# A change to a kernel

A Trainium2 kernel in Tile for eight cores. Each change is traced through the code before it is run; then its result is given, and at the end why.

## The inputs

From the reference program:

~~~python
D_MODEL = 1024
BATCH = 1
SEQ = 256
DEPTH = 1
DEC_BATCH = 1
DEC_SEQ = 1024
PAST_LEN = 128
N_META = 16
ATTN_WIDTH = D_MODEL // 2
POOL_WIDTH = D_MODEL // 2
MIX_WIDTH = ATTN_WIDTH + POOL_WIDTH
N_ATTN_HEADS = 4
ATTN_DV = ATTN_WIDTH // N_ATTN_HEADS
ATTN_DQK = ATTN_DV // 2
QK_COLS = N_ATTN_HEADS * 2 * ATTN_DQK
POOL_WINDOWS = (2, 4, 8, 16)
N_POOL_GROUPS = len(POOL_WINDOWS)
POOL_GROUP = POOL_WIDTH // N_POOL_GROUPS
IN_COLS = 2 * QK_COLS + ATTN_WIDTH + POOL_WIDTH
D_FF = 2816
N_BUCKETS = 32
MAX_DISTANCE = 128
Q_BLOCK = 128
EPS = 1e-6
kernel_name = "hymba_diffattn_pool_macaron_encoder"
_drawn_inputs = setup_float32
def setup_float32(seed: int = 0) -> dict:
    key = jax.random.key(0)
    ks = jax.random.split(key, 32)
    f32 = jnp.float32
    def nrm(k, shape, scale):
        return jax.random.normal(k, shape, f32) * scale
    def gain(k, shape):
        return 1.0 + 0.02 * jax.random.normal(k, shape, f32)
    return {
        "x_prompt": nrm(ks[0], (BATCH, SEQ, D_MODEL), 1.0),
        "x_sample": nrm(ks[1], (DEC_BATCH, DEC_SEQ, D_MODEL), 1.0),
        "meta_tokens": nrm(ks[2], (N_META, D_MODEL), 1.0),
        "rel_bias_table": nrm(ks[3], (N_BUCKETS, N_ATTN_HEADS), 0.5),
        "norm_ffn1": gain(ks[4], (DEPTH, D_MODEL)),
        "ffn1_w_gate": nrm(ks[5], (DEPTH, D_MODEL, D_FF), D_MODEL ** -0.5),
        "ffn1_w_up": nrm(ks[6], (DEPTH, D_MODEL, D_FF), D_MODEL ** -0.5),
        "ffn1_w_down": nrm(ks[7], (DEPTH, D_FF, D_MODEL), D_FF ** -0.5),
        "norm_mix": gain(ks[8], (DEPTH, D_MODEL)),
        "w_in": nrm(ks[9], (DEPTH, D_MODEL, IN_COLS), D_MODEL ** -0.5),
        "lambda_q1": nrm(ks[10], (DEPTH, ATTN_DQK), 0.1),
        "lambda_k1": nrm(ks[11], (DEPTH, ATTN_DQK), 0.1),
        "lambda_q2": nrm(ks[12], (DEPTH, ATTN_DQK), 0.1),
        "lambda_k2": nrm(ks[13], (DEPTH, ATTN_DQK), 0.1),
        "subln_gain": gain(ks[14], (DEPTH, ATTN_DV)),
        "pool_w": nrm(ks[15], (DEPTH, N_POOL_GROUPS, POOL_GROUP, POOL_GROUP), POOL_GROUP ** -0.5),
        "pool_scale": 1.0 + 0.1 * jax.random.normal(ks[16], (DEPTH, POOL_WIDTH), f32),
        "w_out": nrm(ks[17], (DEPTH, MIX_WIDTH, D_MODEL), MIX_WIDTH ** -0.5),
        "norm_ffn2": gain(ks[18], (DEPTH, D_MODEL)),
        "ffn2_w_gate": nrm(ks[19], (DEPTH, D_MODEL, D_FF), D_MODEL ** -0.5),
        "ffn2_w_up": nrm(ks[20], (DEPTH, D_MODEL, D_FF), D_MODEL ** -0.5),
        "ffn2_w_down": nrm(ks[21], (DEPTH, D_FF, D_MODEL), D_FF ** -0.5),
        "norm_final": gain(ks[22], (D_MODEL,)),
    }
def setup_float32(seed=0):
    import zlib
    import numpy as np
    out = dict(_drawn_inputs(seed))
    spreads = {}
    factors = {'norm_ffn1': 5.617,
     'norm_mix': 2.991,
     'lambda_q1': 200.0,
     'subln_gain': 119.135,
     'norm_ffn2': 25.93,
     'norm_final': 22.502,
     'lambda_q2': 64.0,
     'lambda_k2': 33.496,
     'pool_scale': 7.147}
    for name, (base, spread) in spreads.items():
        noise = np.random.default_rng([zlib.crc32(name.encode()), seed]).standard_normal(out[name].shape)
        drawn = base * np.exp(spread * noise) if base else spread * noise
        out[name] = __import__('jax').numpy.asarray(drawn.astype(out[name].dtype))
    for name, factor in factors.items():
        out[name] = (out[name] * factor).astype(out[name].dtype)
    return out
def setup_inputs():
    return {k: jnp.asarray(v).astype(jnp.bfloat16) for k, v in setup_float32(0).items()}
~~~

## The kernel

This version passes the check below. Parts that the changes do not touch are left out, as marked.

~~~python
import math
import numpy as np
import concourse.bass as bass
import concourse.tile as tile
from concourse import mybir
from concourse.replica_groups import get_hbm_peer
BF = mybir.dt.bfloat16
FH = mybir.dt.float16
F32 = mybir.dt.float32
AF = mybir.ActivationFunctionType
ALU = mybir.AluOpType
PSUM = bass.MemoryType.PSUM
# ... lines 13 to 17 left out
NR = 162
NQ = 160
# ... lines 20 to 41 left out
def _counts():
    out = np.zeros((8, 4, NQ), np.float32)
    for r in range(8):
        for g, w in enumerate((2, 4, 8, 16)):
            for base, n, length, lo in ((16 + 128 * r, 128, 1040, 0), (16 + 32 * r, 32, 272, 128)):
                pos = base + np.arange(n)
                c = np.clip(pos + w // 2, 0, length) - np.clip(pos - w // 2, 0, length)
                out[r, g, lo:lo + n] = 1.0 / c
    return out.reshape(8, 4 * NQ)
def kernel(tc, ins, outs):
    nc = tc.nc
    act, dve, pe, pool, sp = nc.scalar, nc.vector, nc.tensor, nc.gpsimd, nc.sync
    DOWN = 0.5 / MSCALE
    with tc.tile_pool(name="const", bufs=1) as cp, tc.tile_pool(name="gu", bufs=8) as gup, tc.tile_pool(
        name="dn", bufs=4
    ) as dnp, tc.tile_pool(name="work", bufs=1) as wk, tc.tile_pool(name="rot", bufs=2) as rot:
        xs = wk.tile([128, 2, 1024], BF, name="xs", tag="hall")
# ... lines 59 to 69 stand in the diff
            ld = sp.dma_start(out=t[:, :, 0:n], in_=ins[nm][0].rearrange("(k p) f -> p k f", p=128)[:, :, c * 256:c * 256 + n])
            return t, ld
        def load_gu(pref, c, n=256):
            return [load_w(pref + nm, c, n) for nm in ("_w_gate", "_w_up")]
        def load_dn2(c):
            t = dnp.tile([128, 22, 256], BF, name="wd", tag="wd")
            ld = sp.dma_start(out=t[:], in_=ins["ffn2_w_down"][0].rearrange("(f p) d -> p f d", p=128)[:, :, c * 256:(c + 1) * 256])
            return t, ld
        gu1 = [load_gu("ffn1", c) for c in range(4)]
        idb = cp.tile([128, 128], BF, name="idb")
# ... lines 80 to 82 left out
        par_p = pid % 2
# ... lines 84 to 87 left out
        ones = cp.tile([128, 128], BF, name="ones")
# ... lines 89 to 93 left out
        G1, G2, G3, G4, GS, GP = 0, 8, 16, 24, 32, 33
        vec2 = cp.tile([30, 128], BF, name="vec2")
        o = 0
        for name, n in (("norm_mix", 8), ("norm_ffn2", 8), ("norm_final", 8), ("subln_gain", 1), ("pool_scale", 4)):
            src = ins[name][:] if len(ins[name].shape) == 1 else ins[name][0]
# ... lines 99 to 102 left out
        tab = cp.tile([32, 4], BF, name="tab")
        pool.dma_start(out=tab[:], in_=ins["rel_bias_table"][:, :])
        oh = wk.tile([32, 1472], BF, name="oh", tag="recv")
        pool.dma_start(out=oh[:, 0:1168], in_=oneh[:, bass.ds(pid * (-128) + 896, 1168)])
        pool.dma_start(out=oh[:, 1168:1472], in_=oneh[:, bass.ds(pid * (-32) + 992, 304)])
        lamv = cp.tile([128, 4, 64], BF, name="lamv")
        for i, nm in enumerate(("lambda_q1", "lambda_k1", "lambda_q2", "lambda_k2")):
            pool.dma_start(out=lamv[:, i, :], in_=ins[nm][:, :].to_broadcast([128, 64]))
        rc = cp.tile([128, 4, NQ], F32, name="rc")
# ... lines 112 to 117 stand in the diff
            lg = wk.tile([128, n], F32, name="lg" + name, tag="rm")
            act.activation(lg[:], pss, AF.Ln, bias=epsc[:], scale=1.0 / 1024)
            rs = wk.tile([128, n], F32, name="rs" + name, tag="rs")
            ex = act.activation(rs[:], lg[:], AF.Exp, scale=-0.5)
            rm = wk.tile([128, n], F32, name="rm" + name, tag="rm")
            dve.tensor_scalar(out=rm[:], in0=rs[:], scalar1=MSCALE, scalar2=None, op0=ALU.mult)
            return rs, rm, ex
        def ffn_up(src, n, chunks, stats, emit_m, pp, fp, ko=range(8)):
            f = 0
            scales = None
            last = None
            for (wg, wu), cols in chunks:
                for j in range(cols // 128):
# ... lines 131 to 140 left out
                    last = act.activation(sg[:], t1[:], AF.Silu)
# ... lines 142 to 144 left out
            with tc.issue_after(last.ins):
                act.preload_act_table_set(LNEXP)
        N2 = 2 * NR
        xT = wk.tile([128, 8, 2, NR], BF, name="xT", tag="big0")
        xg = wk.tile([128, 8, N2], FH, name="xg", tag="big1")
        sqx = wk.tile([128, 8, N2], BF, name="sqx", tag="h1")
        m = wk.tile([128, 11, 2, NR], FH, name="m", tag="m")
# ... lines 152 to 158 stand in the diff
        dve.tensor_copy(gv[:, 0:8], pv[:, 0:8])
        pp_cm = tc.tile_pool(name="psg1", bufs=4, space=PSUM)
        pp = pp_cm.__enter__()
        f1_cm = tc.tile_pool(name="f1", bufs=2)
        f1 = f1_cm.__enter__()
        with tc.tile_pool(name="ps0", bufs=3, space=PSUM) as pt_:
            pts = []
            for k0, k1 in ((0, 3), (3, 6), (6, 8)):
                pt = pt_.tile([128, 3, 2, NR], BF, name="pt")
# ... lines 168 to 175 left out
            def stats1():
# ... lines 177 to 179 left out
                rs, rm, ex = rms_scale(pss[:], N2, "1")
# ... lines 181 to 183 left out
            def side_work():
                pv2 = psl.tile([128, 38], BF, name="pv2", tag="pl")
                pe.transpose(pv2[:, 0:29], vec2[0:29, :], idb[0:29, 0:29])
                dve.tensor_copy(gv[:, 8:37], pv2[:, 0:29])
                dve.tensor_scalar(out=gs8[:], in0=gv[:, GS:GS + 1], scalar1=0.8, scalar2=None, op0=ALU.mult)
                lsb = wk.tile([4, 1472], BF, name="lsb", tag="xch")
                for i in range(0, 1472, 512):
                    n = min(512, 1472 - i)
                    pl = psl.tile([128, 512], F32, name="pl")
                    pe.matmul(pl[0:4, 0:n], lhsT=tab[:], rhs=oh[:, i:i + n], start=True, stop=True)
                    dve.tensor_copy(lsb[:, i:i + n], pl[0:4, 0:n])
                lineS = nc.dram_tensor("bias_line_s", [4, 1168], BF)
# ... lines 196 to 204 stand in the diff
            epso = cp.tile([128, 1], F32, name="epso")
            def lambda_work():
                lp = cp.tile([128, 2, 64], F32, name="lp")
                lsum = cp.tile([128, 2], F32, name="lsum")
                lam = cp.tile([128, 3], F32, name="lam")
                dve.tensor_tensor(out=lp[:], in0=lamv[:, 0::2, :], in1=lamv[:, 1::2, :], op=ALU.mult)
                dve.tensor_reduce(out=lsum[:], in_=lp[:], axis=mybir.AxisListType.X, op=ALU.add)
                le = cp.tile([128, 2], F32, name="le")
                act.activation(le[:], lsum[:], AF.Exp)
                dve.scalar_tensor_tensor(out=lam[:, 0:1], in0=le[:, 0:1], scalar=0.2, in1=le[:, 1:2], op0=ALU.add, op1=ALU.subtract)
                act.activation(lam[:, 2:3], lam[:, 0:1], AF.Abs)
# ... lines 216 to 223 stand in the diff
                    if c < 4:
                        yield gu1[c], 256
                    else:
                        yield gu1[c], 256 if c < 5 else 128
                    if c == 0:
                        for i in range(2):
                            t = dnp.tile([128, 11, 512], BF, name="wd1", tag="wd")
                            sp.dma_start(out=t[:], in_=ins["ffn1_w_down"][0].rearrange("(f p) d -> p f d", p=128)[:, :, i * 512:(i + 1) * 512])
                            dn1.append(t)
                        gu1.append(load_gu("ffn1", 4))
# ... lines 234 to 240 stand in the diff
            def emit_m1(f, t2, sg):
                for i, off in ((0, par_d * NR), (1, NR - par_d * NR)):
                    dve.tensor_tensor(out=m[:, f, i, :], in0=t2[:, bass.ds(off, NR)], in1=sg[:, bass.ds(off, NR)], op=ALU.mult)
            ffn_up(xg, N2, chunks1(), stats1, emit_m1, pp, f1)
        f1_cm.__exit__(None, None, None)
        pp_cm.__exit__(None, None, None)
        lambda_work()
        h1 = wk.tile([128, 8, NR], F32, name="h1", tag="h1")
        ug = wk.tile([128, 8, NR], FH, name="ug", tag="ug")
# ... lines 250 to 255 stand in the diff
            for d in range(8):
                ps = pd.tile([128, NR], F32, name="psd")
                for f in range(11):
                    pe.matmul(ps[:], lhsT=dn1[d // 4][:, f, d % 4 * 128:d % 4 * 128 + 128], rhs=m[:, f, 1, :], start=f == 0, stop=f == 10)
                act.activation(xch[:, d, :], ps[:], AF.Copy, scale=DOWN)
            for arm in tc.SwitchCoreId([mybir.EngineType.Pool], n=128):
                peer = get_hbm_peer(arm.pa)
                for i in range(4):
                    cc.remote_dma(
                        recv[:, 2 * i:2 * i + 2, :], xch[:, 2 * i:2 * i + 2, :], remote_sem=cc.sems[i],
                        pid=peer.peer_pid, routing_id=peer.peer_routing_id, dma_engine_mask=peer.peer_dma_mask,
# ... lines 267 to 275 stand in the diff
            ps = pd.tile([128, NR], F32, name="psd")
            for f in range(11):
                pe.matmul(ps[:], lhsT=dn1[d // 4][:, f, d % 4 * 128:d % 4 * 128 + 128], rhs=m[:, f, 0, :], start=f == 0, stop=f == 10)
            dve.scalar_tensor_tensor(out=h1[:, d, :], in0=ps[:], scalar=DOWN, in1=r2[:, d, :], op0=ALU.mult, op1=ALU.add)
            dve.tensor_scalar(out=ug[:, d, :], in0=h1[:, d, :], scalar1=gv[:, G2 + d:G2 + d + 1], scalar2=None, op0=ALU.mult)
            sq = rot.tile([128, NR], BF, name="sqh")
            act.activation(sq[:], h1[:, d, :], AF.Square)
            if sq_prev is not None:
# ... lines 284 to 289 stand in the diff
        vs, vp = vsp[:, 0, :], vsp[0:34, 1, :]
        pT = wk.tile([128, 4, NR], FH, name="pT")
        hsrc = wk.tile([128, 4, 34], FH, name="hsrc")
        kall = wk.tile([128, 8, 4, NR], FH, name="kall", tag="big0")
        vall = wk.tile([128, 8, 512], FH, name="vall", tag="big1")
        vpt = wk.tile([128, 2, 512], FH, name="vpt", tag="xp1")
        vma = wk.tile([16, 512], FH, name="vma")
        hall = wk.tile([128, 10, 4, 34], FH, name="hall", tag="hall")
        dve.memset(hall[:, 9], 0.0)
        ms_cm = tc.manual_schedule(engines={mybir.EngineType.PE, mybir.EngineType.DVE, mybir.EngineType.Activation, mybir.EngineType.Pool})
        ms_cm.__enter__()
        cx_cm = tc.collective(replica_groups=GROUPS, shared_outs=[kall[:], vall[:], vpt[:], vma[:], hall[:, 1:9]], sems=6)
        cx = cx_cm.__enter__()
        def gather(i, dst, src, pat):
            cx.remote_dma_broadcast_einops(dst, src, remote_sem=cx.sems[i], repeat=pat)
            cx.wait_inc(cx.sems[i], 16, acquire=[dst])
# ... lines 306 to 313 stand in the diff
                pe.matmul(ph[h][:], lhsT=win[2 + h // 2][:, k, h % 2 * 128:h % 2 * 128 + 128], rhs=ug[:, k, :], start=k == 0, stop=False)
            if k == 3:
                pe.matmul(pss[:], lhsT=ones[:], rhs=sq_prev[:], start=False, stop=True)
        rs2, _, _ = rms_scale(pss[:], NR, "2")
        for h in range(4):
            pe.matmul(ph[h][:], lhsT=win[2 + h // 2][:, 7, h % 2 * 128:h % 2 * 128 + 128], rhs=ug[:, 7, :], start=False, stop=True)
            dve.tensor_tensor(out=kT[:, h, :], in0=ph[h][:], in1=rs2[:], op=ALU.mult)
        gather(0, kall[:], kT[:], "R p h t -> S p R h t")
        pc = psl.tile([128, 2], F32, name="pc", tag="pl")
        rsc = wk.tile([128, 2], F32, name="rsc")
        for h in range(4):
            pk = pp.tile([128, NR], F32, name="pk")
# ... lines 326 to 332 left out
        for i, (t, n, c0) in enumerate(((vs, 128, 0), (vp, 34, 128))):
# ... lines 334 to 336 left out
                    pe.matmul(pvv[0:n, j * 256:(j + 1) * 256], lhsT=ug[:, k, c0:c0 + n], rhs=win[4 + j][:, k, :], start=k == 0, stop=k == 7)
            act.activation(t[0:n, :], pvv[0:n, :], AF.Copy, scale=rsc[0:n, i:i + 1])
            if i == 0:
                gather(1, vall[:], vs, "R p f -> S p R f")
# ... lines 341 to 348 stand in the diff
        h2 = wk.tile([128, 8, NQ], F32, name="h2", tag="h2")
# ... lines 350 to 365 stand in the diff
                        for c in range(2):
                            r = slice(64 * c, 64 * c + 64)
                            for h in range(4):
                                b = 32 * (3 - h)
                                pe.matmul(S[b:b + 32, c, 16:272].rearrange("p (r j) -> p r j", r=8), lhsT=qT[r, h, 0:32], rhs=kall[r, :, h, 128:160], start=True, stop=True, tile_position=(64 * c, b))
                                pe.matmul(S[b:b + 32, c, 0:16], lhsT=qT[r, h, 0:32], rhs=kall[r, :, h, 160:162], start=True, stop=True, tile_position=(64 * c, b))
                        for h in range(4):
                            for c in range(2):
# ... lines 374 to 380 stand in the diff
                            pe.matmul(self.S[c][:, b, :].rearrange("p (r j) -> p r j", r=4), lhsT=qT[r, self.h, 32:160], rhs=kall[r, 4 * b:4 * b + 4, self.h, 0:128], start=True, stop=True)
                def soft(self, c):
                    S, h = self.S[c], self.h
                    L = at.tile([128, 1040], F32, name="L")
                    mm = at.tile([128, 2], F32, name="mm")
                    self.P[c] = at.tile([128, 1040], FH, name=f"P{c}")
                    if h is None:
# ... lines 388 to 393 left out
                        P = self.P[c]
# ... lines 395 to 401 left out
                def diags(self):
                    if self.h is None:
                        for c in range(2):
                            dve.tensor_tensor(out=self.s[:, c:c + 1], in0=self.sc[c][:, 0:1], in1=self.sc[c][:, 1:2], op=ALU.add)
                    al = at.tile([128, 2], F32, name="al")
                    dve.reciprocal(out=al[:], in_=self.s[:])
                    dve.tensor_tensor(out=al[:], in0=al[:], in1=coef[:], op=ALU.mult)
                    self.dg = []
                    for c in range(2):
# ... lines 411 to 437 stand in the diff
                    if self.h is None:
                        for h in range(4):
                            for j in range(2):
                                i = pe.matmul(po[:, 0, 32 * h:32 * h + 32], lhsT=vpt[:, j, h * 128:(h + 1) * 128], rhs=self.aT[:, j, 32 * h:32 * h + 32], start=j == 0, stop=False)
                                first = first or i
                            pe.matmul(po[:, 0, 32 * h:32 * h + 32], lhsT=vma[:, h * 128:(h + 1) * 128], rhs=self.aT[0:16, 2, 32 * h:32 * h + 32], start=False, stop=True)
                    else:
                        h = self.h
# ... lines 446 to 473 stand in the diff
                gather(5, hall[:, 1:9], hsrc[:], "R p g t -> S p R g t")
                cx_cm.__exit__(None, None, None)
            def pool_branch():
                st = wk.tile([128, 4, 192], F32, name="st", tag="xch")
                pool.tensor_copy(st[:, :, 8:136], pT[:, :, 0:128])
                pool.tensor_copy(st[:, :, 152:184], pT[:, :, 128:160])
                pool.tensor_copy(hall[:, 0, :, 8:16].rearrange("p g (r m) -> p g r m", r=4), hall[:, 5:9, :, 32:34].rearrange("p r g m -> p g r m"))
                pool.tensor_copy(hall[:, 0, :, 24:32], hall[:, 0, :, 8:16])
                for a, d, b in ((0, 0, 8), (136, 2, 0), (144, 0, 24), (184, 2, 16)):
                    pool.tensor_copy(st[:, :, a:a + 8], hall[:, bass.ds(pid + d, 1), :, b:b + 8].squeeze(1))
                cs, width = st, 192
                for g, w in enumerate((2, 4, 8, 16)):
                    half = w // 2
                    nw = width - half
                    nx = wk.tile([128, 4, 192], F32, name=f"pl{g}", tag=("recv", "pl1")[g % 2])
                    pool.tensor_tensor(out=nx[:, g:4, 0:nw], in0=cs[:, g:4, 0:nw], in1=cs[:, g:4, half:half + nw], op=ALU.add)
                    cs, width = nx, nw
                    tmp = wk.tile([128, NQ], F32, name="ptmp")
# ... lines 492 to 569 stand in the diff
            name="psq", bufs=1, space=PSUM
        ) as pq, tc.tile_pool(name="pst", bufs=2, space=PSUM) as pt_:
            ys = [fp.tile([HG, 1026], BF, name=f"ys{g}", bufs=1) for g in range(2)]
            ya = [wk.tile([HG, 8, 1026], BF, name=f"ya{g}", tag=f"big{g}") for g in range(2)]
            cc_cm = tc.collective(replica_groups=GROUPS, shared_outs=[ya[0][:], ya[1][:]], sems=8)
            cc = cc_cm.__enter__()
            nb = 0
            def chunks2():
                for c in range(11):
                    if c >= 2:
                        gu2.append(load_gu("ffn2", c))
                    yield gu2[c], 256
            def emit_m2(f, t2, sg):
                dve.tensor_tensor(out=m2[:, f, :], in0=t2[:], in1=sg[:], op=ALU.mult)
            def stats2():
                pss = pq.tile([128, NQ], F32, name="pss3")
                for n, d in enumerate(KORD):
                    pe.matmul(pss[:], lhsT=ones[:], rhs=sq2[:, d, :], start=n == 0, stop=n == 7)
# ... lines 588 to 594 stand in the diff
                pt = pt_.tile([HG, 128], BF, name="pt")
# ... lines 596 to 602 stand in the diff
                    rs = rot.tile([HG, 1], F32, name="rsx")
                    act.activation(rs[:], lg[:], AF.Exp, scale=-0.5)
                    dve.tensor_copy(ys[g][:, 1024:1025], rs[:])
                    dve.tensor_tensor(out=ys[g][:, 1025:1026], in0=rs[:], in1=ys[g][:, 1024:1025], op=ALU.subtract)
                if hi:
                    cc.remote_dma_broadcast_einops(ya[g][:, :, lo:hi], ys[g][:, lo:hi], remote_sem=cc.sems[nb], repeat="R p f -> S p R f")
                    cc.wait_inc(cc.sems[nb], 16, acquire=[ya[g][:, :, lo:hi]])
                    nb += 1
            rsas = {}
            def out_rows(g, pairs):
                t = ya[g]
                if g not in rsas:
                    rsas[g] = fp.tile([HG, 8], F32, name="rsa")
                    dve.tensor_tensor(out=rsas[g][:], in0=t[:, :, 1024], in1=t[:, :, 1025], op=ALU.add)
                rsa = rsas[g]
                os_ = outs[1][0].rearrange("(r p) f -> p r f", p=128)
                op_ = outs[0][0].rearrange("(r p) f -> p r f", p=32)
                for q in pairs:
                    for r in (2 * q, 2 * q + 1):
                        if r in (1, 4, 7):
                            act.activation(t[:, r, 0:1024], t[:, r, 0:1024], AF.Copy, scale=rsa[:, r:r + 1])
                        else:
                            dve.tensor_scalar(out=t[:, r, 0:1024], in0=t[:, r, 0:1024], scalar1=rsa[:, r:r + 1], scalar2=None, op0=ALU.mult)
                    rr = slice(2 * q, 2 * q + 2)
                    if g == 0:
                        sp.dma_start(out=os_[0:80, rr, :], in_=t[:, rr, 0:1024])
                    else:
                        sp.dma_start(out=os_[80:128, rr, :], in_=t[0:48, rr, 0:1024])
                        sp.dma_start(out=op_[:, rr, :], in_=t[48:80, rr, 0:1024])
            pend = None
            for g in range(2):
                c0 = HG * g
                ssn = pq.tile([128, 1], F32, name="ssn", tag="pss3")
                for d in range(8):
                    ps = pp.tile([128, NQ], F32, name="psgu")
                    for f in range(22):
                        pe.matmul(ps[:, 0:HG], lhsT=dn2[d // 2][0][:, f, d % 2 * 128:d % 2 * 128 + 128], rhs=m2[:, f, c0:c0 + HG], start=f == 0, stop=f == 21)
                    h3 = rot.tile([128, HG], F32, name="h3")
                    dve.scalar_tensor_tensor(out=h3[:], in0=ps[:, 0:HG], scalar=DOWN, in1=h2[:, d, c0:c0 + HG], op0=ALU.mult, op1=ALU.add)
                    sq = rot.tile([128, HG], BF, name="sqf")
                    act.activation(sq[:], h3[:], AF.Square)
                    z = rot.tile([128, HG], BF, name="z")
                    dve.tensor_scalar(out=z[:], in0=h3[:], scalar1=gv[:, G4 + d:G4 + d + 1], scalar2=None, op0=ALU.mult)
# ... lines 646 to 654 stand in the diff
~~~

## The check

Each version is built for the chip and then run in the instruction-level simulator with its race detector on. The run must end, and the outputs must be finite and agree with the reference within bounds. A version can fail by a data race, a semaphore race, a deadlock, NaN or inf, wrong values, a read of memory that it has not written, or a refusal by the build. The simulator fills memory that was never written with NaN and refuses most reads of bytes that still belong to an earlier tile. Tile gives a tile its slot at its first write; tiles of one tag take their slots in the order in which the code first writes them, while other ready work may be reordered; a deadlock over slots is found when the kernel is built.

## Change 1, to the kernel above

~~~diff
--- before.py
+++ after.py
@@ -59,11 +59,10 @@
         xp = [wk.tile([34, 1024], BF, name=f"xp{i}", tag=f"xp{i}") for i in range(2)]
         vecs = cp.tile([38, 128], BF, name="vecs")
         sp.dma_start(out=xs[:], in_=ins["x_sample"][0].rearrange("(s p) f -> p s f", s=2))
-        act.dma_start(out=xp[0][0:32, :], in_=ins["x_prompt"][0][0:32, :])
-        sp.dma_start(out=xp[1][0:32, :], in_=ins["x_prompt"][0][32:64, :])
         act.dma_start(out=vecs[0:8, :], in_=ins["norm_ffn1"][0].rearrange("(k p) -> k p", p=128))
-        for i in range(2):
-            act.dma_start(out=xp[i][32:34, :], in_=ins["meta_tokens"][2 * i:2 * i + 2, :])
+        for i, q in enumerate((act, pool)):
+            sp.dma_start(out=xp[i][0:32, :], in_=ins["x_prompt"][0][32 * i:32 * i + 32, :])
+            q.dma_start(out=xp[i][32:34, :], in_=ins["meta_tokens"][2 * i:2 * i + 2, :])
         act.preload_act_table_set(LNEXP)
         def load_w(nm, c, n=256):
             t = gup.tile([128, 8, 256], BF, name="w", tag="w")
@@ -112,6 +111,9 @@
         pool.dma_start(out=rc[:].rearrange("p g t -> p (g t)"), in_=cnts[bass.ds(pid, 1), :].to_broadcast([128, 4 * NQ]))
         pw = cp.tile([128, 4, 128], BF, name="pw")
         pool.dma_start(out=pw[:], in_=ins["pool_w"][0].rearrange("g c d -> c g d"))
+        psc = cp.tile([128, 512], BF, name="psc")
+        pool.dma_start(out=psc[:], in_=ins["pool_scale"][:, :].to_broadcast([128, 512]))
+        pws = cp.tile([128, 4, 128], FH, name="pws")
         gv = cp.tile([128, 38], F32, name="gv")
         gs8 = cp.tile([128, 1], F32, name="gs8")
         def rms_scale(pss, n, name):
@@ -152,7 +154,7 @@
         psl_cm = tc.tile_pool(name="psl", bufs=1, space=PSUM)
         psl = psl_cm.__enter__()
         warm = psl.tile([128, 512], F32, name="pl")
-        for _ in range(32):
+        for _ in range(40):
             pe.matmul(warm[:, 0:128], lhsT=ones[:], rhs=ones[:], start=True, stop=True)
         pv = psl.tile([128, 38], BF, name="pv", tag="pl")
         pe.transpose(pv[:, 0:8], vecs[0:8, :], idb[0:8, 0:8])
@@ -196,9 +198,7 @@
                 lineP = nc.dram_tensor("bias_line_p", [4, 304], BF)
                 pool.dma_start(out=lineS[:, :], in_=lsb[:, 0:1168])
                 pool.dma_start(out=lineP[:, :], in_=lsb[:, 1168:1472])
-                pool.dma_start(out=Wr[:], in_=bass.AP(lineS, 0, [[1, 128], [1168, 4], [1, 1040]]))
-                for b in range(4):
-                    pool.dma_start(out=Wpr[32 * b:32 * b + 32, :], in_=bass.AP(lineP, (3 - b) * 304, [[1, 32], [1, 272]]))
+                bias_lines.extend((lineS, lineP))
             Wr = cp.tile([128, 4, 1040], BF, name="Wr")
             Wpr = cp.tile([128, 272], BF, name="Wpr")
             coef = cp.tile([128, 2], F32, name="coef")
@@ -216,8 +216,10 @@
                 dve.tensor_scalar(out=lam[:, 1:2], in0=lam[:, 2:3], scalar1=1.0, scalar2=None, op0=ALU.add)
                 dve.reciprocal(out=coef[:, 0:1], in_=lam[:, 1:2])
                 dve.scalar_tensor_tensor(out=coef[:, 1:2], in0=lam[:, 0:1], scalar=-1.0, in1=coef[:, 0:1], op0=ALU.mult, op1=ALU.mult)
+                dve.tensor_tensor(out=pws[:], in0=pw[:], in1=psc[:].rearrange("p (g d) -> p g d", g=4), op=ALU.mult)
                 dve.scalar_tensor_tensor(out=epso[:], in0=coef[:, 0:1], scalar=EPS, in1=coef[:, 0:1], op0=ALU.mult, op1=ALU.mult)
             dn1, dn2 = [], []
+            bias_lines = []
             win = {}
             def chunks1():
                 for c in range(6):
@@ -234,7 +236,6 @@
                     if c == 1:
                         gu1.append(load_gu("ffn1", 5, 128))
                         side_work()
-                        dn2.extend(load_dn2(i) for i in range(2))
                     if c >= 2:
                         for nm, i in {2: (("K", 2), ("K", 3)), 3: (("Q", 0), ("Q", 1)), 4: (("V", 4), ("V", 5)), 5: (("P", 6),)}[c]:
                             win[i] = load_w("w_in", i)[0]
@@ -250,6 +251,8 @@
         xch = wk.tile([128, 8, NR], F32, name="xch", tag="xch")
         recv = wk.tile([128, 8, NR], F32, name="recv", tag="recv")
         r2 = wk.tile([128, 8, NR], F32, name="r2", tag="h2")
+        pp_cm = tc.tile_pool(name="psp", bufs=4, space=PSUM)
+        pp = pp_cm.__enter__()
         pd_cm = tc.tile_pool(name="psd1", bufs=3, space=PSUM)
         pd = pd_cm.__enter__()
         with tc.collective(replica_groups=GROUPS, shared_outs=[recv[:]], sems=4, alternate_barrier_sems=True) as cc:
@@ -267,9 +270,13 @@
                     )
             for i in range(4):
                 cc.wait_inc(cc.sems[i], 16, acquire=[recv[:, 2 * i:2 * i + 2, :]])
+        lineS, lineP = bias_lines
+        pool.dma_start(out=Wr[:], in_=bass.AP(lineS, 0, [[1, 128], [1168, 4], [1, 1040]]))
+        for b in range(4):
+            pool.dma_start(out=Wpr[32 * b:32 * b + 32, :], in_=bass.AP(lineP, (3 - b) * 304, [[1, 32], [1, 272]]))
         for i in range(4):
             sl = slice(2 * i, 2 * i + 2)
-            pool.tensor_tensor(out=r2[:, sl, :], in0=recv[:, sl, :], in1=xT[:, sl, bass.ds(par_p, 1), :].squeeze(2), op=ALU.add)
+            radd = pool.tensor_tensor(out=r2[:, sl, :], in0=recv[:, sl, :], in1=xT[:, sl, bass.ds(par_p, 1), :].squeeze(2), op=ALU.add)
         pss = psl.tile([128, NR], F32, name="pss2", tag="pl")
         sq_prev = None
         for d in range(8):
@@ -284,6 +291,10 @@
                 pe.matmul(pss[:], lhsT=ones[:], rhs=sq_prev[:], start=d == 1, stop=False)
             sq_prev = sq
         win[7] = load_w("w_in", 7)[0]
+        def hold(ld, ins_):
+            tc.add_manual_dep(ld.ins, ins_.ins.name, mybir.DependencyInfo(mybir.DependencyClass.Sync, mybir.DependencyReason.DATA), reason="prefetch behind the exchange")
+        dn2.append(load_dn2(0))
+        hold(dn2[0][1], radd)
         kT = wk.tile([128, 4, NR], FH, name="kT")
         qT = wk.tile([128, 4, NQ], FH, name="qT")
         vsp = wk.tile([128, 2, 512], FH, name="vsp", tag="xp0")
@@ -306,8 +317,6 @@
         def proj(ps, i, n):
             for k in range(8):
                 pe.matmul(ps, lhsT=win[i // 2][:, k, i % 2 * 128:i % 2 * 128 + 128], rhs=ug[:, k, 0:n], start=k == 0, stop=k == 7)
-        pp_cm = tc.tile_pool(name="psp", bufs=4, space=PSUM)
-        pp = pp_cm.__enter__()
         ph = [pp.tile([128, NR], F32, name="pk") for _ in range(4)]
         for k in range(7):
             for h in range(4):
@@ -341,8 +350,8 @@
         for j in range(2):
             gather(2 + j, vpt[:, j, :], vp[16 * j:16 * j + 16, :], "R p f -> S (R p) f")
         gather(4, vma[:], vp[32:34, :], "R p f -> S (R p) f")
+        pd_cm.__exit__(None, None, None)
         pp_cm.__exit__(None, None, None)
-        pd_cm.__exit__(None, None, None)
         psl_cm.__exit__(None, None, None)
         mix = wk.tile([128, 8, NQ], FH, name="mix")
         pooled = wk.tile([128, 4, NQ], FH, name="pooled")
@@ -350,16 +359,16 @@
         xg2 = wk.tile([128, 8, NQ], FH, name="xg2", tag="ug")
         sq2 = wk.tile([128, 8, NQ], BF, name="sq2", tag="xch2")
         gated = []
-        with tc.tile_pool(name="psA", bufs=2, space=PSUM) as pA, tc.tile_pool(name="psO", bufs=2, space=PSUM) as pO, tc.tile_pool(
-            name="psS", bufs=2, space=PSUM
-        ) as pS, tc.tile_pool(name="att", bufs=2) as at:
+        with tc.tile_pool(name="psO", bufs=2, space=PSUM) as pO, tc.tile_pool(name="psS", bufs=2, space=PSUM) as pS, tc.tile_pool(
+            name="psA", bufs=2, space=PSUM
+        ) as pA, tc.tile_pool(name="att", bufs=2) as at:
             Lm = at.tile([128, 2, 4, 16], F32, name="Lm", bufs=1)
             mmin = at.tile([128, 2, 4], F32, name="mmin", bufs=1)
             class Item:
                 def __init__(self, h):
                     self.h, self.P, self.S = h, [None, None], [None, None]
                     self.s = at.tile([128, 2], F32, name="s")
-                def mm(self):
+                def mm(self, cs=range(2)):
                     if self.h is None:
                         S = pS.tile([128, 2, 512], F32, name="S")
                         self.S = [S, S]
@@ -374,7 +383,7 @@
                                 r = slice(64 * c, 64 * c + 64)
                                 pe.matmul(S[:, c, 288 + 16 * h:304 + 16 * h], lhsT=qT[r, h, 32:160], rhs=kall[r, :, h, 160:162], start=True, stop=True)
                         return
-                    for c in range(2):
+                    for c in cs:
                         r = slice(64 * c, 64 * c + 64)
                         self.S[c] = pS.tile([128, 2, 512], F32, name="S")
                         for b in range(2):
@@ -411,27 +420,27 @@
                         t = at.tile([128, 128], FH, name=f"dg{c}")
                         dve.tensor_scalar(out=t[:], in0=idr[:], scalar1=al[:, c:c + 1], scalar2=None, op0=ALU.mult)
                         self.dg.append(t)
-                def turn(self):
-                    self.aT = at.tile([128, 9, 128], FH, name="aT")
-                    groups = [[(0, 128), (128, 128), (256, 16)]] if self.h is None else [
+                def turn(self, grp):
+                    if grp == 0:
+                        self.aT = at.tile([128, 9, 128], FH, name="aT")
+                    groups = [[(0, 128), (128, 128), (256, 16)], [], []] if self.h is None else [
                         [(16 + 128 * i, 128) for i in range(4)], [(16 + 128 * i, 128) for i in range(4, 8)], [(0, 16)]]
-                    b0 = 0
-                    self.evac = []
-                    for bl in groups:
-                        pa = pA.tile([128, 4, 128], F32, name="pa")
-                        for i, (lo, n) in enumerate(bl):
-                            for c in range(2):
-                                pe.matmul(pa[0:n, i, :], lhsT=self.P[c][:, lo:lo + n], rhs=self.dg[c][:], start=c == 0, stop=c == 1)
-                        full = sum(1 for _, n in bl if n == 128)
-                        for i0, i1, n in ((0, full, 128), (full, len(bl), 16)):
-                            if i1 > i0:
-                                self.copy(pa[0:n, i0:i1, :], self.aT[0:n, b0 + i0:b0 + i1, :], b0 == 4)
-                        b0 += len(bl)
-                def copy(self, src, dst, on_dve):
-                    if on_dve:
-                        dve.tensor_copy(dst, src)
-                    else:
-                        act.activation(dst, src, AF.Copy)
+                    bl = groups[grp]
+                    if not bl:
+                        return
+                    b0 = 4 * grp
+                    pa = pA.tile([128, 4, 128], F32, name="pa")
+                    for i, (lo, n) in enumerate(bl):
+                        for c in range(2):
+                            pe.matmul(pa[0:n, i, :], lhsT=self.P[c][:, lo:lo + n], rhs=self.dg[c][:], start=c == 0, stop=c == 1)
+                    full = sum(1 for _, n in bl if n == 128)
+                    for i0, i1, n in ((0, full, 128), (full, len(bl), 16)):
+                        if i1 > i0:
+                            src, dst = pa[0:n, i0:i1, :], self.aT[0:n, b0 + i0:b0 + i1, :]
+                            if grp == 1:
+                                self.evac1 = lambda src=src, dst=dst: dve.tensor_copy(dst, src)
+                            else:
+                                act.activation(dst, src, AF.Copy)
                 def values(self):
                     po = self.po = pO.tile([128, 4, 128], F32, name="po")
                     first = None
@@ -446,28 +455,33 @@
                         for b in range(8):
                             pe.matmul(po[:, 0, :], lhsT=vall[:, b, h * 128:(h + 1) * 128], rhs=self.aT[:, b, :], start=b == 0, stop=False)
                         pe.matmul(po[:, 0, :], lhsT=vma[:, h * 128:(h + 1) * 128], rhs=self.aT[0:16, 8, :], start=False, stop=True)
+                    return first
+                def square(self):
                     self.sq = at.tile([128, 128], BF, name="sqo")
-                    act.activation(self.sq[:], po[:, 0, :], AF.Square)
-                    return first
-                def norm(self, fill=lambda: None):
-                    po = self.po
-                    pe.matmul(po[:, 1, :], lhsT=ones[:], rhs=self.sq[:], start=True, stop=True)
-                    fill()
+                    act.activation(self.sq[:], self.po[:, 0, :], AF.Square)
+                    pe.matmul(self.po[:, 1, :], lhsT=ones[:], rhs=self.sq[:], start=True, stop=True)
+                def scale(self):
                     lg = at.tile([128, 128], F32, name="lgo")
-                    act.activation(lg[:], po[:, 1, :], AF.Ln, bias=epso[:], scale=1.0 / 128)
-                    rs = at.tile([128, 128], F32, name="rso")
-                    act.activation(rs[:], lg[:], AF.Exp, scale=-0.5)
+                    act.activation(lg[:], self.po[:, 1, :], AF.Ln, bias=epso[:], scale=1.0 / 128)
+                    self.rs = at.tile([128, 128], F32, name="rso")
+                    act.activation(self.rs[:], lg[:], AF.Exp, scale=-0.5)
+                def mixed(self):
+                    po, rs = self.po, self.rs
                     if self.h is None:
                         dst, a, b = mix[:, 0:4, 128:160], po[:, 0, :].rearrange("p (h i) -> p h i", h=4), rs[:].rearrange("p (h i) -> p h i", h=4)
                     else:
                         dst, a, b = mix[:, self.h, 0:128], po[:, 0, :], rs[:]
                     dve.scalar_tensor_tensor(out=dst, in0=a, scalar=gs8[:], in1=b, op0=ALU.mult, op1=ALU.mult)
-            def pool_projection():
+            pks = []
+            def pool_projection(g):
+                p = pA if g < 2 else pO
+                pk = p.tile([128, 4, 128], F32, name="pk", tag="pa" if g < 2 else "po")
+                pk = pk[:].rearrange("p a b -> p (a b)")[:, 0:NR]
+                proj(pk, 12 + g, NR)
+                pks.append(pk)
+            def pool_send():
                 for g in range(4):
-                    pk = pA.tile([128, 4, 128], F32, name="pa")
-                    pk = pk[:].rearrange("p a b -> p (a b)")[:, 0:NR]
-                    proj(pk, 12 + g, NR)
-                    dve.tensor_tensor(out=pT[:, g, :], in0=pk, in1=rs2[:], op=ALU.mult)
+                    dve.tensor_tensor(out=pT[:, g, :], in0=pks[g], in1=rs2[:], op=ALU.mult)
                 for a, b in ((0, 0), (8, 120), (16, 128), (24, 152)):
                     dve.tensor_copy(hsrc[:, :, a:a + 8], pT[:, :, b:b + 8])
                 dve.tensor_copy(hsrc[:, :, 32:34], pT[:, :, 160:162])
@@ -492,78 +506,99 @@
                     pool.tensor_tensor(out=tmp[:, 0:128], in0=nx[:, g, 8 - half:136 - half], in1=rc[:, g, 0:128], op=ALU.mult)
                     pool.tensor_tensor(out=tmp[:, 128:160], in0=nx[:, g, 152 - half:184 - half], in1=rc[:, g, 128:160], op=ALU.mult)
                     pool.tensor_tensor(out=pooled[:, g, :], in0=tmp[:], in1=pT[:, g, 0:NQ], op=ALU.subtract)
-            items = [Item(None)]
+            def pool_mix():
+                for b in range(2):
+                    pg = pA.tile([128, 4, 128], F32, name="pa")
+                    for i in range(2):
+                        pe.matmul(pg[:, 2 * i:2 * i + 2, :].rearrange("p a b -> p (a b)")[:, 0:NQ], lhsT=pws[:, 2 * b + i, :], rhs=pooled[:, 2 * b + i, :], start=True, stop=True)
+                    act.activation(mix[:, 4 + 2 * b:6 + 2 * b, :], pg[:].rearrange("p (i a) b -> p i (a b)", i=2)[:, :, 0:NQ], AF.Copy)
+            acc, late = [], []
+            def w_acc(d):
+                return acc[d // 2][:, d % 2, 0:NQ] if d < 4 else late[d // 2 - 2][:, 2 * (d % 2):2 * (d % 2) + 2, :].rearrange("p a b -> p (a b)")[:, 0:NQ]
+            def w_out(ks, ds, first, last):
+                for d in ds:
+                    for k in ks:
+                        pe.matmul(w_acc(d), lhsT=wo[d // 2][0][:, k, d % 2 * 128:d % 2 * 128 + 128], rhs=mix[:, k, :], start=first and k == ks[0], stop=last and k == ks[-1])
+            def late_add(b, base):
+                dve.tensor_tensor(out=h2[:, 4 + 2 * b:6 + 2 * b, :], in0=late[b][:].rearrange("p (i a) b -> p i (a b)", i=2)[:, :, 0:NQ], in1=base[:, 4 + 2 * b:6 + 2 * b, 0:NQ], op=ALU.add)
+            items = [Item(None)] + [Item(h) for h in range(4)]
             items[0].mm()
+            items[1].mm((0,))
             items[0].soft(0)
             items[0].soft(1)
+            pool_projection(0)
+            pool_projection(1)
+            items[1].mm((1,))
+            pool_projection(2)
+            pool_projection(3)
             for i in range(5):
                 cur = items[i]
-                nxt = None
-                if i < 4:
-                    nxt = Item(i)
-                    items.append(nxt)
-                    nxt.mm()
+                prev = items[i - 1] if i else None
+                nxt = items[i + 1] if i < 4 else None
+                if nxt:
                     nxt.soft(0)
-                if i == 0:
-                    pool_projection()
-                    pool_branch()
+                if prev:
+                    prev.square()
+                if i == 4:
+                    prev.scale()
                 cur.diags()
+                cur.turn(0)
+                cur.turn(1)
+                cur.turn(2)
+                if prev and i < 4:
+                    prev.scale()
+                if i == 3:
+                    pool_mix()
+                if i < 3:
+                    items[i + 2].mm((0,))
                 if nxt:
                     nxt.soft(1)
+                if i < 3:
+                    items[i + 2].mm((1,))
+                if i == 0:
+                    pool_send()
+                    pool_branch()
                 if i == 4:
-                    acc = [pS.tile([128, 2, 512], F32, name="S") for _ in range(2)]
-                    def w_out(ks, ds):
-                        for k in ks:
-                            for d in ds:
-                                pe.matmul(acc[d // 2][:, d % 2, 0:NQ], lhsT=wo[d // 2][0][:, k, d % 2 * 128:d % 2 * 128 + 128], rhs=mix[:, k, :], start=k == 4, stop=k == 3)
-                    def w_late(d, ks):
-                        for k in ks:
-                            pe.matmul(late[d // 2 - 2][:, 2 * (d % 2):2 * (d % 2) + 2, :].rearrange("p a b -> p (a b)")[:, 0:NQ], lhsT=wo[d // 2][0][:, k, d % 2 * 128:d % 2 * 128 + 128], rhs=mix[:, k, :], start=k == ks[0], stop=k == ks[-1])
-                    def late_add(b, base):
-                        dve.tensor_tensor(out=h2[:, 4 + 2 * b:6 + 2 * b, :], in0=late[b][:].rearrange("p (i a) b -> p i (a b)", i=2)[:, :, 0:NQ], in1=base[:, 4 + 2 * b:6 + 2 * b, 0:NQ], op=ALU.add)
-                    w_out((4, 5, 6, 7, 0, 1), range(4))
-                cur.turn()
+                    prev.mixed()
+                if i:
+                    cur.evac1()
                 if i == 4:
-                    w_out((2,), range(4))
+                    w_out((2,), range(4), False, False)
+                    late.append(pO.tile([128, 4, 128], F32, name="po"))
+                    w_out((4, 5, 6, 7, 0, 1, 2), (4, 5), True, True)
+                    late_add(0, h1)
                 first = cur.values()
-                if i == 4:
-                    late = [pA.tile([128, 4, 128], F32, name="pa") for _ in range(2)]
-                    w_late(4, (4, 5, 6, 7, 0, 1, 2))
-                    cur.norm(lambda: [w_late(d, (4, 5, 6, 7, 0, 1, 2)) for d in (5, 6, 7)] + [late_add(b, h1) for b in range(2)])
-                else:
-                    cur.norm()
+                if i == 3:
+                    acc.extend(pS.tile([128, 2, 512], F32, name="S") for _ in range(2))
+                    w_out((4, 5, 6, 7, 0, 1), range(4), True, False)
+                if prev and i < 4:
+                    prev.mixed()
                 if i == 0:
                     wo = [load_w("w_out", j) for j in range(4)]
-                    gated += wo
-                    gu2 = []
-                    for c in range(2):
-                        gu2.append(load_gu("ffn2", c))
-                        gated += gu2[-1]
-                    for j in range(2, 4):
-                        dn2.append(load_dn2(j))
-                        gated.append(dn2[-1])
-                    for _, ld in gated:
-                        tc.add_manual_dep(ld.ins, first.ins.name, mybir.DependencyInfo(mybir.DependencyClass.Sync, mybir.DependencyReason.DATA), reason="prefetch behind the exchange")
-                if i == 3:
-                    for g in range(4):
-                        pg = pA.tile([128, 4, 128], F32, name="pa")
-                        pg = pg[:].rearrange("p a b -> p (a b)")[:, 0:NQ]
-                        pe.matmul(pg, lhsT=pw[:, g, :], rhs=pooled[:, g, :], start=True, stop=True)
-                        dve.tensor_scalar(out=mix[:, 4 + g, :], in0=pg, scalar1=gv[:, GP + g:GP + g + 1], scalar2=None, op0=ALU.mult)
+                    gu2 = [load_gu("ffn2", c) for c in range(2)]
+                    dn2.extend(load_dn2(j) for j in range(1, 4))
+                    for _, ld in wo + gu2[0] + gu2[1] + dn2[1:]:
+                        hold(ld, first)
+            cur.square()
+            late.append(pA.tile([128, 4, 128], F32, name="pa"))
+            w_out((4, 5, 6, 7, 0, 1, 2), (6, 7), True, True)
+            cur.scale()
+            late_add(1, h1)
+            cur.mixed()
             def finish(d):
-                act.activation(sq2[:, d, :], h2[:, d, :], AF.Square)
-                (pool if d % 2 else dve).tensor_scalar(out=xg2[:, d, :], in0=h2[:, d, :], scalar1=gv[:, G3 + d:G3 + d + 1], scalar2=None, op0=ALU.mult)
-            for d in range(4):
-                w_out((3,), (d,))
-            for d in range(4, 8):
-                w_late(d, (3,))
-            for d in range(4):
-                dve.tensor_tensor(out=h2[:, d, :], in0=acc[d // 2][:, d % 2, 0:NQ], in1=h1[:, d, 0:NQ], op=ALU.add)
-                finish(d)
+                act.activation(sq2[:, d:d + 2, :], h2[:, d:d + 2, :], AF.Square)
+                for e, dd in ((dve, d), (pool, d + 1)):
+                    e.tensor_scalar(out=xg2[:, dd, :], in0=h2[:, dd, :], scalar1=gv[:, G3 + dd:G3 + dd + 1], scalar2=None, op0=ALU.mult)
+            w_out((3,), (4, 5), True, True)
+            w_out((3,), range(4), False, True)
+            w_out((3,), (6, 7), True, True)
+            late_add(0, h2)
+            finish(4)
             for b in range(2):
-                late_add(b, h2)
-                finish(4 + 2 * b)
-                finish(5 + 2 * b)
+                dve.tensor_tensor(out=h2[:, 2 * b:2 * b + 2, :], in0=acc[b][:, :, 0:NQ], in1=h1[:, 2 * b:2 * b + 2, 0:NQ], op=ALU.add)
+                finish(2 * b)
+            late_add(1, h2)
+            finish(6)
         m2 = wk.tile([128, 22, NQ], FH, name="m2", tag="m")
         HG = NQ // 2
         with tc.tile_pool(name="fin", bufs=2) as fp, tc.tile_pool(name="psg2", bufs=4, space=PSUM) as pp, tc.tile_pool(
@@ -588,7 +623,7 @@
                 rs3, rm3, ex = rms_scale(pss[:], NQ, "3")
                 act.preload_act_table_set(SILU)
                 return rs3, rm3
-            KORD = tuple(range(8))
+            KORD = (4, 5, 0, 1, 2, 3, 6, 7)
             ffn_up(xg2, NQ, chunks2(), stats2, emit_m2, pp, fp, KORD)
             def back(g, d, z, sq, ssn):
                 nonlocal nb
@@ -596,7 +631,7 @@
                 pe.transpose(pt[:], z[:], idb[:])
                 pe.matmul(ssn[0:HG, 0:1], lhsT=sq[:], rhs=ones[:, 0:1], start=d == 0, stop=d == 7)
                 dve.tensor_copy(ys[g][:, 128 * d:128 * d + 128], pt[:])
-                lo, hi = {1: (0, 256), 3: (256, 512), 5: (512, 768), 7: (768, 1026)}.get(d, (0, 0))
+                lo, hi = ({3: (0, 512), 5: (512, 768), 7: (768, 1026)}, {1: (0, 256), 3: (256, 512), 5: (512, 768), 6: (768, 896), 7: (896, 1026)})[g].get(d, (0, 0))
                 if d == 7:
                     lg = rot.tile([HG, 1], F32, name="lgx")
                     act.activation(lg[:], ssn[0:HG, :], AF.Ln, bias=epsc[0:HG], scale=1.0 / 1024)
@@ -646,9 +681,10 @@
                     if pend:
                         back(*pend)
                     pend = (g, d, z, sq, ssn)
-                    if g == 1 and d >= 5:
-                        out_rows(0, ((0,), (1,), (2, 3))[d - 5])
+                    if g == 1 and d >= 6:
+                        out_rows(0, (d - 6,))
             back(*pend)
             cc_cm.__exit__(None, None, None)
+            out_rows(0, (2, 3))
             out_rows(1, range(4))
             ms_cm.__exit__(None, None, None)
~~~

### Trace

1. The hunks in the diff's order.
   - Prompt and meta loads move to other queues (xp0, xp1).
   - New const tiles `psc` and `pws`.
   - Warm-up runs 40 matmuls instead of 32.
   - Loads of `Wr`/`Wpr` move behind the first collective, through `bias_lines`.
   - `pws` is computed in `lambda_work`.
   - `dn2` loads move (tag wd, 4 slots), and a `hold` helper is added.
   - Pool `psp` opens earlier, before `psd1`.
   - psO/psS/psA are reordered, and `mm`, `turn`, `values`, `norm` are split (tags S, pa, po).
   - The pool projections use both pa and po slots; `pool_mix` writes mix[4:8].
   - `w_out` uses `acc` (two S tiles) and `late` (one po, one pa).
   - The five-trip loop is reordered.
   - `finish` works on pairs, KORD changes, and the broadcast spans and output rows are regrouped.

2. Front loads. `sp.dma_start(out=xp[i][0:32, :] ...[32 * i:32 * i + 32, :])` gives rows 0–31 to xp0 and 32–63 to xp1, as before. Meta rows 0–1 and 2–3 go to rows 32–33. The bytes are the same, and these are plain DMAs from SP, ACT and Pool queues.

3. `pws` is FH [128,4,128], made by DVE from `pw` and `psc`, both loaded by Pool DMA. Does `psc` have the column order that the old per-partition scale had? Old: `gv[:, GP + g]` scaled output row d of group g, that is pool_scale[128g + d]. New: pws[c,g,d] = pw[c,g,d]·psc[128g+d], and d is the output row of `lhsT=pws[:, g, :]`. This is the same product. `lambda_work()` runs before `pool_mix`, so the bytes exist. The added space is 1 KiB + 1 KiB per partition.

4. `bias_lines`: the list is created before `chunks1` is run by `ffn_up`, and `side_work` extends it at c == 1. `lineS, lineP = bias_lines` comes later and finds two entries. The DRAM reads follow the DRAM writes in code order, which gives tracked dependencies.

5. PSUM while `psp` is open: 4 banks for pk, 3 for psd, 1 for psl gives 8. The three pools were open together earlier too. The exits now run pd, pp, psl, the reverse of the opening order. Attention: pO 2 × 1, pS 2 × 2, pA 2 × 1 gives 8 banks.

6. Tag wd: dn1 takes slots 0 and 1, dn2[0] slot 2, dn2[1] slot 3, dn2[2] and dn2[3] the slots of dn1, whose last readers are the h1 matmuls. `hold(dn2[0][1], radd)` names a Pool instruction that needs none of these loads, and `first` of trip 0 needs none of the held loads either. No cycle arises.

7. S slots A and B. items[0] takes A, items[1] c=0 takes B, c=1 takes A after `items[0].soft(0)` and `soft(1)`. Trip 0: items[2] c=0 takes B after `nxt.soft(0)`, c=1 takes A after `nxt.soft(1)`. Trip 2 places items[4] the same way. Trip 3: `acc` takes B and A after both softs of items[4]. The order holds.

8. pa slots: pool_projection(0) and (1) take both. Trip 0's `turn(0)` needs one before `pool_send` appears in the code. Can that close a cycle? PE waits for DVE's `pT[:, 0, :]` multiply. DVE reaches it after `diags` and items[1].soft(1), whose S[1] was produced before the loop. ACT's copy of `pa` sits ahead of its part of soft(1), so a cycle would need a DVE instruction in soft that reads an ACT result from that same soft. The deciding body of `soft` is left out; the printed lines show no such link.

9. po slots: pks[2] and pks[3] hold both until `pool_send`, which precedes `cur.values()` of trip 0. Later the values tiles alternate: the tile of items[i-2] is freed by its `mixed`, issued in trip i-1. At trip 4 late[0] takes the slot of items[2], freed in trip 3, and items[4] takes that of items[3], whose `mixed` comes earlier in trip 4.

10. `evac1` is set only for grp 1 with h not None; `if i: cur.evac1()` skips trip 0. aT offsets are 0, 4 and 8, matching the nine blocks. For h None, blocks 0–1 and 2 land as `values` reads them.

11. Who writes each mix row before `w_out` reads it? `mixed` writes `mix[:, self.h, 0:128]`, and for h None columns 128:160 of rows 0–3. items is [None, h0, h1, h2, h3], so items[2] is h=1.
    - Trip 1: prev is items[0]; columns 128:160 of rows 0–3 are written.
    - Trip 2: prev is items[1]; mix[:,0,0:128] is written.
    - Trip 3: prev is items[2]; mix[:,1,0:128] is due from `if prev and i < 4: prev.mixed()`.

    In trip 3 the code places before that line:
    `w_out((4, 5, 6, 7, 0, 1), range(4), True, False)`.
    Its k=5..7 and 4 rows come from `pool_mix` in the same trip, earlier; k=0 from trip 2. For k=1 the matmul takes `rhs=mix[:, 1, :]`, all 160 columns. Columns 0–127 have no writer yet.

12. Does any other line write them first? The only writers of rows 0–3 are `mixed`; `pool_mix` writes `mix[:, 4 + 2 * b:6 + 2 * b, :]`. items[2].mixed() is called once, after this `w_out`. `mix` is allocated in `wk` with bufs=1 and no shared tag, so its slot has no earlier tile of that tag. Tile follows code order, so the later DVE write becomes a write-after-read behind the PE read; it cannot move ahead. The read reaches 128 columns that were never written, on every schedule. It closes no cycle: these matmuls do not need items[2].mixed(), so the run gets this far.

13. The k=2 accumulation in trip 4 has `prev.mixed()` (items[3], h=2) before it, and k=3 follows `cur.mixed()`. Those two are in order, and so is k=1 in late[0], which is written in trip 4. Only the trip 3 call is early.

14. Accumulation flags in `acc`: d=0 and d=1 lie in separate banks of one S tile, start on k=4 of trip 3, stop on k=3 at the end. In late, d=4 and 5 share a bank, but each group ends before the next starts, so a cleared bit does no harm.

15. Tail. late[1] of pA is filled after the last turn. `late_add(0, h1)` precedes the restarted k=3 matmuls, which then add through `late_add(0, h2)`. `finish(4)` covers 4 and 5, then 0–3, then 6 and 7: the order of KORD. Broadcast counts: 3 for g=0 and 5 for g=1, eight in all, equal to `sems=8`; the spans cover 0–1026 in each. `out_rows(0, ...)` handles pairs 0, 1, then 2, 3.

16. Weighing. The possible cycle of step 8 rests on unseen lines and is not shown. The read of step 11 is certain: mix row 1, columns 0–127, is consumed one statement before its only writer. The simulator's fill there is NaN, so NaN would follow into `acc` and h2; the first event is the read of unwritten memory, which ranks ahead. The forecast is a failure by that read.

Verdict before the run: it reads memory that it has not written, or goes out of bounds (chance of passing: 4 in 100).

### Result

The version read memory that it had not written, or went out of bounds.

~~~text
concourse.bass_interp.WorkerFailure: Worker process crashed during simulation: 3 (exit code 1), 5 (exit code 1), 6 (exit code 1), 8 (exit code 1)
Worker 3 raised RuntimeError: Attempt to read data for sbuf tensor mix_1594 (id: 124) accessed memory that's partially uninitialized
(The other workers' errors are in this exception's `raised`, and on stderr.)
~~~

## Trying a fix

Steps 11 and 12 found it. The `partially uninitialized` tensor `mix_1594` is `mix`: trip 3 reads `rhs=mix[:, 1, :]` before `items[2].mixed()` fills columns 0 to 127. The repair must issue that `mixed` first; swapping the two blocks keeps the early k=1 accumulation and its `start`/`stop` flags.

~~~diff
--- before.py
+++ after.py
@@ -569,9 +569,9 @@
                     late_add(0, h1)
                 first = cur.values()
+                if prev and i < 4:
+                    prev.mixed()
                 if i == 3:
                     acc.extend(pS.tile([128, 2, 512], F32, name="S") for _ in range(2))
                     w_out((4, 5, 6, 7, 0, 1), range(4), True, False)
-                if prev and i < 4:
-                    prev.mixed()
                 if i == 0:
                     wo = [load_w("w_out", j) for j in range(4)]
~~~

Row 1 is complete before its first reader; rows 2 and 3 already were. The new wait of PE on DVE closes no cycle: `mixed` needs only `prev.scale()` and the values of trip 2, both issued earlier. No tile, slot or count is added. The build completed before, so slots held. What remains is a fault hidden later, in the `late` sums, the pairs of `finish` or the eight broadcasts; the recount finds none. Chance of passing: 88 in 100.

The patched version passed the check.

The run confirms that the swap removes the unwritten read, with no race, deadlock or wrong value behind it; the patched version was not run on a chip. It cures the fault, since PE now waits at k=1 for the data it needs, and no part of the change is given up. Moving k=1 into the trip 4 call beside k=2, which was not run, would also place the read after its writer.

## Why change 1 failed

A write placed after a read in code order waits behind that read, and the simulator refuses most reads of bytes that nothing has written, this matmul's read of `mix` included. The rule comes from how Tile tracks dependencies and from the check. In the kernel before the change, `cur.norm()` wrote each head's row in its own trip and `w_out` first ran in trip 4. On a chip (not run) TensorE would add stale SBUF bytes into `acc` for d 0 to 3.

The trace in hindsight. Step 11 decided the case, and step 12 showed that no other line writes columns 0 to 127 of that row earlier. Recounted, the 8 PSUM banks of step 5, the slot turns of S and po in steps 7 and 9, and the 3 + 5 = 8 broadcasts of step 15 hold. Step 8 left a doubt that rested on the body of `soft`, which is left out. The patched version has the same `turn(0)` ahead of `pool_send`, so its pass settles that doubt: no slot deadlock arises there. The trace named no second fault, and the run showed none.

To carry over. When a step that writes one row of a shared tile is deferred by a loop trip and an accumulation over those rows is started early, list for each row index in the early call the trip and statement of every writer of the columns that the call reads. Check that together they cover those columns before the call in code order.
